# A change to a kernel

A Trainium2 kernel in raw Bass. Each change is traced through the code before it is run; then its result is given, and at the end why.

## The inputs

From the reference program:

~~~python
D_MODEL = 1024
BATCH = 1
SEQ = 1024
DEPTH = 2
N_MIXERS = 2
N_LRU_LAYERS = (DEPTH + 1) // 2
N_SB_LAYERS = DEPTH // 2
LRU_HEADS = max(4, D_MODEL // 64)
LRU_BLOCK = max(16, (((4 * D_MODEL) // 3) // LRU_HEADS) // 16 * 16)
LRU_WIDTH = LRU_HEADS * LRU_BLOCK
LRU_C = 8.0
CONV_WIDTH = 4
SB_HEAD_DIM = 64
SB_HEADS = max(4, D_MODEL // SB_HEAD_DIM)
SB_WIDTH = SB_HEADS * SB_HEAD_DIM
Q_BLOCK = 128
RMS_EPS = 1e-6
kernel_name = "hybrid_rglru_stickbreaking_trunk"
_drawn_inputs = setup_inputs
def setup_inputs(seed: int = 0) -> dict:
    key = jax.random.key(seed)
    ks = jax.random.split(key, 12)
    f32 = jnp.float32
    x = jax.random.normal(ks[0], (BATCH, SEQ, D_MODEL), f32)
    norm_g = 1.0 + 0.02 * jax.random.normal(ks[1], (DEPTH, D_MODEL), f32)
    final_norm_g = 1.0 + 0.02 * jax.random.normal(ks[2], (D_MODEL,), f32)
    lru_w_in = jax.random.normal(ks[3], (N_LRU_LAYERS, D_MODEL, 2 * LRU_WIDTH), f32) * D_MODEL ** -0.5
    lru_conv_w = jax.random.normal(ks[4], (N_LRU_LAYERS, CONV_WIDTH, LRU_WIDTH), f32) * CONV_WIDTH ** -0.5
    lru_conv_b = 0.01 * jax.random.normal(ks[5], (N_LRU_LAYERS, LRU_WIDTH), f32)
    lru_w_gates = jax.random.normal(ks[6], (N_LRU_LAYERS, LRU_HEADS, LRU_BLOCK, 2 * LRU_BLOCK), f32) * LRU_BLOCK ** -0.5
    lru_b_gates = 0.01 * jax.random.normal(ks[7], (N_LRU_LAYERS, LRU_HEADS, 2 * LRU_BLOCK), f32)
    u = jax.random.uniform(ks[8], (N_LRU_LAYERS, LRU_WIDTH), f32, minval=0.9, maxval=0.999)
    a0 = u ** (1.0 / LRU_C)
    lru_lambda = jnp.log(a0) - jnp.log1p(-a0)
    lru_w_out = jax.random.normal(ks[9], (N_LRU_LAYERS, LRU_WIDTH, D_MODEL), f32) * LRU_WIDTH ** -0.5
    sb_w_in = jax.random.normal(ks[10], (N_SB_LAYERS, D_MODEL, 4 * SB_WIDTH), f32) * D_MODEL ** -0.5
    sb_w_out = jax.random.normal(ks[11], (N_SB_LAYERS, SB_WIDTH, D_MODEL), f32) * SB_WIDTH ** -0.5
    return {"x": x, "norm_g": norm_g, "final_norm_g": final_norm_g,
            "lru_w_in": lru_w_in, "lru_conv_w": lru_conv_w, "lru_conv_b": lru_conv_b,
            "lru_w_gates": lru_w_gates, "lru_b_gates": lru_b_gates, "lru_lambda": lru_lambda,
            "lru_w_out": lru_w_out, "sb_w_in": sb_w_in, "sb_w_out": sb_w_out}
def setup_inputs(seed=0):
    import zlib
    import numpy as np
    out = dict(_drawn_inputs(seed))
    spreads = {}
    factors = {'norm_g': 3.594, 'final_norm_g': 2.784, 'lru_b_gates': 8.0}
    for name, (base, spread) in spreads.items():
        noise = np.random.default_rng([zlib.crc32(name.encode()), seed]).standard_normal(out[name].shape)
        drawn = base * np.exp(spread * noise) if base else spread * noise
        out[name] = __import__('jax').numpy.asarray(drawn.astype(out[name].dtype))
    for name, factor in factors.items():
        out[name] = (out[name] * factor).astype(out[name].dtype)
    return out
~~~

## The kernel

This version passes the check below. Parts that the changes do not touch are left out, as marked.

~~~python
import concourse.bass as bass
from concourse import mybir
from contextlib import ExitStack
P = 128
T = 1024
D = 1024
KD = D // P
HALF = 512
LRU = 1280
LT = LRU // P
GRP = 5
EPS = 1e-6
N_IN = 2 * LT
N_GATE = N_IN + 2 * KD
PAIRS = 8
HD = 64
N_QKV = N_GATE + PAIRS
N_OUT2 = N_QKV + 3 * PAIRS
N_ALL = N_OUT2 + KD
UNITS = 16
ROUNDS = 24
SCALE = HD ** -0.5
MASKED = -1e30
Y_POOL, Y_DVE = 5, 2
PAR_G, PAR_CW, PAR_CB, PAR_BR, PAR_BI, PAR_LAM, PAR_FG = 0, 16, 56, 66, 76, 86, 96
PAR = 104
def build(nc, xT, params, weights, w_gate, kept, out):
    F32, F32R, BF16 = mybir.dt.float32, mybir.dt.float32r, mybir.dt.bfloat16
    ALU, ACT = mybir.AluOpType, mybir.ActivationFunctionType
    ctx = ExitStack()
    with ctx:
        def sb(name, shape, dt=F32):
            return ctx.enter_context(nc.sbuf_tensor(name, shape, dt))
        def sem(name):
            return ctx.enter_context(nc.semaphore(name))
        class Count:
            def __init__(self, name, credit=0):
                self.sem, self.credit = sem(name), credit
            def after(self, t):
                return self.sem, t + 1 + self.credit
        split = sb("split", [P, 22 * T], F32R)
        h_hi, h_lo = split[:, 0:KD * T], split[:, KD * T:2 * KD * T]
        xb_hi, xb_lo = split[:, 16 * T:19 * T], split[:, 19 * T:22 * T]
        rows = sb("rows", [P, LT * T])
        w_stage = sb("w_stage", [P, D])
        w_hi = sb("w_hi", [P, 2, D], F32R)
        w_lo = sb("w_lo", [P, 2, D], F32R)
        scale = sb("scale", [P, T])
        par = sb("par", [P, PAR])
        tiny = sb("tiny", [P, 7, LT])
        ones = sb("ones", [P, 1])
        eps = sb("eps", [P, 1])
        zero = sb("zero", [P, 1])
        ident = sb("ident", [P, P])
        ident_b = sb("ident_b", [P, P], BF16)
        mask = sb("mask", [P, P], BF16)
        with ExitStack() as turn:
            def tb(name, shape, dt=F32):
                return turn.enter_context(nc.sbuf_tensor(name, shape, dt))
            gw_stage = tb("gw_stage", [P, 3 * 256])
            gw_hi = tb("gw_hi", [P, 3 * 256], F32R)
# ... lines 62 to 81 left out
        sq_buf = {0: (gated[:, 2, :], gated), 1: (gated[:, 2, :], gated), 2: (fin_sum[:, :], fin_sq)}
        ps = [ctx.enter_context(nc.psum_tensor(f"ps{i}", [P, T], F32)) for i in range(4)]
# ... lines 84 to 86 left out
        x1_loaded = [sem("x1_loaded0"), sem("x1_loaded1")]
        stored = sem("stored")
        act_step, dve_step, pool_step, decay_ready, consts = (
            sem("act_step"), sem("dve_step"), sem("pool_step"), sem("decay_ready"), sem("consts"))
        w_hi_ready, w_lo_ready, w_used = Count("w_hi_ready"), Count("w_lo_ready"), Count("w_used", 2)
        gw_hi_ready, gw_lo_ready = Count("gw_hi_ready"), Count("gw_lo_ready", 1)
        sq_ready, sq_added = Count("sq_ready"), Count("sq_added")
        sums_done, root_done, scale_ready = Count("sums_done"), Count("root_done"), Count("scale_ready")
        hhi_ready, hlo_ready = Count("hhi_ready"), Count("hlo_ready")
        taps_ready, conv_done = Count("taps_ready", 1), Count("conv_done", 1)
        xbhi_ready, xblo_ready = Count("xbhi_ready"), Count("xblo_ready", 2)
        gated_done, gsig_done, gsilu_done = Count("gated_done", 1), Count("gsig_done"), Count("gsilu_done")
        ri_done, ri_sig, root_ready, lru_done = Count("ri_done", 2), Count("ri_sig", 1), Count("root_ready"), Count("lru_done", 2)
        yhi_act, yhi_pool, ylo_pool, ylo_dve = Count("yhi_act"), Count("yhi_pool"), Count("ylo_pool"), Count("ylo_dve")
# ... lines 101 to 104 left out
        khi_done, klo_done, kdup_done = Count("khi_done"), Count("klo_done"), Count("kdup_done")
        vturn_done, vhi_done, vlo_done = Count("vturn_done"), Count("vhi_done"), Count("vlo_done")
        z_ready, sig_done, scan_done, att_done = Count("z_ready"), Count("sig_done"), Count("scan_done"), Count("att_done")
        turn_done, ahi_done, alo_done = Count("turn_done"), Count("ahi_done"), Count("alo_done", 2)
        av_done, opart_done, o_done = Count("av_done", 1), Count("opart_done"), Count("o_done", 2)
        ohi_ready, olo_ready = Count("ohi_ready"), Count("olo_ready")
        x2_done, gain_done, fin_dve, fin_pool = Count("x2_done", 2), Count("gain_done"), Count("fin_dve"), Count("fin_pool")
        credited = [w_used, gw_lo_ready, taps_ready, conv_done, xblo_ready, gated_done, ri_done, ri_sig, lru_done,
                    x1_done, pg_done, silu_done, alo_done, av_done, o_done, x2_done]
        class Chain:
            def __init__(self, eng, s):
                self.eng, self.s, self.base, self.k = eng, s, 0, 0
            def __call__(self, ins):
                self.k += 1
                ins.then_inc(self.s, 1)
                self.eng.wait_ge(self.s, self.base + self.k)
            def enter(self, i, per):
                self.start, self.per = self.base + self.k, per
                self.base, self.k = self.start + i * per, 0
            def leave(self, trips):
                assert self.k == self.per, (self.k, self.per)
                self.base, self.k = self.start + trips * self.per, 0
        def at(t, n=T):
            return slice(t * n, t * n + n)
        def dram_tile(src, t):
            return src[bass.ds(t, 1)].rearrange("a p n -> p (a n)")
        def y_col(c):
            return (c * T, (KD + c) * T) if c < KD else ((8 + c) * T, (10 + c) * T)
# ... lines 133 to 139 left out
        FILL = [1, 1, 2, 2, 2, 2, 2, 2, 2, 2, 2, 2, 2, 0, 0, 0]
        assert sum(FILL) == 3 * KD
        Q_AT, K_AT, V_AT = 4, 8, 12
        W_HI_AT = (Q_AT + 1, K_AT + 1, V_AT + 1)
        W_LO_AT = (Q_AT + 1, K_AT + 1, V_AT + 2), (Q_AT + 2, K_AT + 2, V_AT + 3)
        SPLIT_AT, OUT_AT = (0, 0, 1, 1, 2, 2, 3), (2, 3, 5, 7, 9, 11, 12)
        def left(u):
            return T - (PLAN[u % UNITS][2] + 1) * P
        block = ctx.enter_context(nc.Block())
        @block.sync
        def _(sp):
            def load_weights(n, width=D):
                sp.wait_ge(*w_lo_ready.after(n - 1))
                sp.dma_start(w_stage[:, 0:width], dram_tile(weights, n)[:, 0:width]).then_inc(w_loaded, 16)
            sp.dma_start(par[:, :], params).then_inc(par_loaded, 16)
            for k in range(KD):
                sp.dma_start(rows[:, at(k)], xT[k]).then_inc(x_loaded[k], 16)
                if k == 1:
                    sp.dma_start(w_stage[:, :], weights[0]).then_inc(w_loaded, 16)
            load_weights(1)
            with sp.Fori(0, 2) as g:
                for j in range(GRP):
                    J = g * GRP + j
                    sp.wait_ge(*gw_lo_ready.after(J - 1))
                    sp.dma_start(gw_stage[:, :], dram_tile(w_gate, J)).then_inc(gw_loaded, 16)
                    for m in range(2):
                        load_weights(J * 2 + m + 2)
            def residual_load(dt, q):
                sp.wait_ge(*x1_done.after(dt - 2))
                sp.dma_start(work[:, q, :], dram_tile(xT, dt)).then_inc(xs_loaded[q], 16)
            load_weights(N_IN + 2, GRP * P)
            sp.wait_ge(*lru_done.after(LT - 1))
            with sp.Fori(0, KD // 2 - 1) as i:
                for q in range(2):
                    dt = i * 2 + q
                    residual_load(dt, q)
                    for m in range(2):
                        load_weights(dt * 2 + m + N_IN + 3, GRP * P)
            residual_load(KD - 2, 0)
            load_weights(N_GATE - 1, GRP * P)
            load_weights(N_GATE)
            residual_load(KD - 1, 1)
            load_weights(N_GATE + 1)
            with sp.Fori(0, KD) as k:
                sp.wait_ge(*x1_done.after(k))
                sp.dma_start(dram_tile(kept, k), rows[:, bass.ts(k, T)]).then_inc(x1_kept, 16)
            with sp.Fori(N_GATE + 2, N_OUT2 + 2) as n:
                load_weights(n)
            sp.wait_ge(x1_kept, 16 * KD)
            sp.wait_ge(*olo_ready.after(PAIRS - 1))
            def last_loads(dt, q, more):
                sp.wait_ge(*x2_done.after(dt - 2))
                sp.dma_start(fin_x[:, q, :], dram_tile(kept, dt)).then_inc(x1_loaded[q], 16)
                if more:
                    load_weights(dt + N_OUT2 + 2)
            with sp.Fori(0, KD // 2 - 1) as i:
                for q in range(2):
                    last_loads(i * 2 + q, q, True)
            for q in range(2):
                last_loads(KD - 2 + q, q, False)
            for k in range(KD):
                sp.wait_ge(*(fin_pool.after(k // 4) if k % 4 == 3 else fin_dve.after(k - k // 4)))
                sp.dma_start(out[k], fin_out[:, k, :]).then_inc(stored, 16)
            sp.wait_ge(stored, 16 * KD)
        @block.gpsimd
        def _(pool):
            link = Chain(pool, pool_step)
            for c in credited:
                pool.sem_inc(c.sem, c.credit)
            nc.gpsimd.memset(ones[:, :], 1.0).then_inc(consts, 1)
            nc.gpsimd.memset(eps[:, :], EPS).then_inc(consts, 1)
            nc.gpsimd.memset(zero[:, :], 0.0).then_inc(consts, 1)
            nc.gpsimd.memset(taps[:, 0:4], 0.0).then_inc(consts, 1)
            link(nc.gpsimd.memset(ident[:, :], 0.0))
            nc.gpsimd.affine_select(out=ident[:, :], in_=ident[:, :], compare_op=ALU.not_equal, fill=1.0,
                                    base=0, pattern=[[-1, P]], channel_multiplier=1).then_inc(consts, 1)
            pool.wait_ge(consts, 5)
            nc.gpsimd.tensor_copy(ident_b[:, :], ident[:, :]).then_inc(consts, 1)
            link(nc.gpsimd.memset(mask[:, :], 0.0))
            nc.gpsimd.affine_select(out=mask[:, :], in_=mask[:, :], compare_op=ALU.is_ge, fill=MASKED,
                                    base=-1, pattern=[[-1, P]], channel_multiplier=1).then_inc(consts, 1)
            def low(dst, src, hi):
                return nc.gpsimd.tensor_tensor(dst, src, hi.bitcast(F32), ALU.subtract)
            def weight_lo(n, m, width=D):
                pool.wait_ge(*w_hi_ready.after(n))
                low(w_lo[:, m, 0:width], w_stage[:, 0:width], w_hi[:, m, 0:width]).then_inc(w_lo_ready.sem, 1)
            for n in range(2):
                weight_lo(n, n)
            with pool.Fori(0, 2) as g:
                for j in range(GRP):
                    J = g * GRP + j
# ... lines 231 to 254 left out
            def silu(p, m):
                pool.wait_ge(*bsig_done.after(p))
                nc.gpsimd.tensor_tensor(rows[:, at(p) if isinstance(p, int) else bass.ts(p, T)],
                                        rows[:, at(p) if isinstance(p, int) else bass.ts(p, T)], beta[:, m, :],
                                        ALU.mult).then_inc(silu_done.sem, 1)
# ... lines 260 to 267 left out
            def k_lower(p, s, h):
                pool.wait_ge(*khi_done.after(p))
                own = slice(h * HD, h * HD + HD)
                low(k_low[own, s, :], proj[own, :], k_pair[own, s, h, :]).then_inc(klo_done.sem, 1)
                pool.wait_ge(*klo_done.after(2 * p + h))
            def weight_lo_half(n, m, half):
                if half == 0:
                    pool.wait_ge(*w_hi_ready.after(n))
                ins = low(w_lo[:, m, at(half, HALF)], w_stage[:, at(half, HALF)], w_hi[:, m, at(half, HALF)])
                if half == 1:
                    ins.then_inc(w_lo_ready.sem, 1)
            def attend(p, u):
                lo = left(u)
                pool.wait_ge(*scan_done.after(p * UNITS + u))
                nc.gpsimd.tensor_tensor(beta[:, u % 2, lo:T], beta[:, u % 2, lo:T], fail[:, u % 2, lo + 1:T + 1],
                                        ALU.mult).then_inc(att_done.sem, 1)
            def pair(i, s, more):
                p = i * 2 + s
                for u in range(UNITS):
                    if u + 1 < UNITS:
                        attend(p, u + 1)
                    elif more:
                        attend(p + 1, 0)
                    if more and u in (K_AT + 3, K_AT + 4):
                        pool.wait_ge(*att_done.after(p * UNITS + u + 1))
                        k_lower(p + 1, 1 - s, u - K_AT - 3)
                    for half in range(2):
                        if more and u in W_LO_AT[half]:
                            c = 3 * s + W_LO_AT[half].index(u) + N_QKV + 5
                            weight_lo_half(i * 6 + c, c % 2, half)
            weight_lo(N_QKV + 2, 0)
            pool.wait_ge(*w_lo_ready.after(N_QKV + 2))
            k_lower(0, 0, 0)
            k_lower(0, 0, 1)
# ... lines 302 to 306 left out
                    pair(i, s, True)
            pair(PAIRS // 2 - 1, 0, True)
            pair(PAIRS // 2 - 1, 1, False)
            with pool.Fori(0, KD // 2 - 1) as i:
                for m in range(2):
                    weight_lo(i * 2 + m + N_OUT2 + 2, m)
            pool.wait_ge(*scale_ready.after(2))
            pool.wait_ge(*gain_done.after(KD - 1))
            for k in (3, 7):
                nc.gpsimd.tensor_tensor(fin_out[:, k, :], rows[:, at(k)], scale[:, :], ALU.mult).then_inc(fin_pool.sem, 1)
        @block.scalar
        def _(act):
            link = Chain(act, act_step)
            def weight_hi(n, m, width=D):
                act.wait_ge(w_loaded, (n + 1) * 16)
                act.wait_ge(*w_used.after(n - 2))
                nc.scalar.copy(w_hi[:, m, 0:width], w_stage[:, 0:width]).then_inc(w_hi_ready.sem, 1)
            def square(k, t):
                total, ring = sq_buf[t]
                if k >= 3:
                    act.wait_ge(*sq_added.after((KD - 1) * t + k - 3))
                dst = total if k == 0 else ring[:, k % 2, :]
                nc.scalar.activation(dst, rows[:, at(k)], ACT.Square).then_inc(sq_ready.sem, 1)
            def h_high(k, gain):
                nc.scalar.activation(h_hi[:, at(k)], rows[:, at(k)], ACT.Copy, scale=par[:, gain + k:gain + k + 1]).then_inc(hhi_ready.sem, 1)
            def root(t):
                act.wait_ge(*sums_done.after(t))
                nc.scalar.activation(scale[:, :], ps[2][:, :], ACT.Sqrt, bias=eps[:, :], scale=1.0 / D).then_inc(root_done.sem, 1)
            act.wait_ge(par_loaded, 16)
            link(nc.scalar.activation(tiny[:, 0, :], par[:, PAR_LAM:PAR_LAM + LT], ACT.Abs))
            link(nc.scalar.activation(tiny[:, 0, :], tiny[:, 0, :], ACT.Exp, scale=-1.0))
            for k in range(KD):
                act.wait_ge(x_loaded[k], 16)
                square(k, 0)
                h_high(k, PAR_G)
                if k == 2:
                    weight_hi(0, 0)
                if k == 5:
                    weight_hi(1, 1)
            act.wait_ge(consts, 5)
            root(0)
            def gates(J, j):
                act.wait_ge(*ri_done.after(J))
                act.wait_ge(*lru_done.after(J - 1))
                nc.scalar.activation(work[:, 1, :], ps[3][:, :], ACT.Sigmoid, bias=par[:, bass.ds(PAR_BI + J, 1)])
                ins = nc.scalar.activation(work[:, 0, :], ps[2][:, :], ACT.Sigmoid, bias=par[:, bass.ds(PAR_BR + J, 1)])
                ins.then_inc(ri_sig.sem, 1)
                act.wait_ge(*ri_sig.after(J))
                nc.scalar.activation(work[:, 3, :], work[:, 0, :], ACT.Exp, scale=tiny[:, 6, bass.ds(J, 1)])
                link(nc.scalar.activation(work[:, 0, :], work[:, 0, :], ACT.Tanh, scale=tiny[:, 5, bass.ds(J, 1)]))
                nc.scalar.activation(work[:, 2, :], work[:, 0, :], ACT.Sqrt).then_inc(root_ready.sem, 1)
            act.wait_ge(decay_ready, 1)
            with act.Fori(0, 2) as g:
                link.enter(g, GRP)
                for j in range(GRP):
                    J = g * GRP + j
                    weight_hi(J * 2 + 2, 0)
                    act.wait_ge(*conv_done.after(J))
                    act.wait_ge(*ri_done.after(J - 1 if j == 0 else J - 2))
                    nc.scalar.copy(xb_hi[:, at(j % 3)], conv[:, j % 3, :]).then_inc(xbhi_ready.sem, 1)
                    weight_hi(J * 2 + 3, 1)
                    act.wait_ge(*gated_done.after(J))
# ... lines 369 to 381 left out
            for i in range(KD // 2):
# ... lines 383 to 394 left out
                weight_hi(n + 3, 1, last)
            act.wait_ge(*w_used.after(N_GATE - 1))
            for k in range(GRP, KD):
                h_high(k, PAR_G + KD)
            weight_hi(N_GATE + 2, 0)
            root(1)
            weight_hi(N_GATE + 3, 1)
            def gate_sigmoid(p, m):
                act.wait_ge(*pg_done.after(p))
                act.wait_ge(*silu_done.after(p - 2))
                nc.scalar.activation(beta[:, m, :], rows[:, at(p) if isinstance(p, int) else bass.ts(p, T)], ACT.Sigmoid).then_inc(bsig_done.sem, 1)
            gate_sigmoid(0, 0)
            gate_sigmoid(1, 1)
            with act.Fori(1, PAIRS // 2) as i:
# ... lines 409 to 423 left out
            def v_high(p, s):
                act.wait_ge(*vturn_done.after(p))
                nc.scalar.copy(v_pair[:, s, :, :, 0:HD], ps[0][:, :].rearrange("p (k h d) -> p k h d", k=KD, h=2)).then_inc(vhi_done.sem, 1)
            def sigmoids(p, u, free=True):
                lo = left(u)
                U = p * UNITS + u
# ... lines 430 to 442 left out
            def o_high(p):
                act.wait_ge(*o_done.after(p * KD + KD - 1))
                nc.scalar.copy(h_hi[:, at(p)], rows[:, at(p)]).then_inc(ohi_ready.sem, 1)
            def pair(i, s, more):
                p = i * 2 + s
                for u, h, b, r, n in PLAN:
                    act.wait_ge(*av_done.after(p * UNITS + u - 1))
                    for x in range(n):
                        cnt, bank = min(4, b + 1 - 4 * x), (r + x) % 2
                        act.wait_ge(*turn_done.after(p * ROUNDS + r + x))
                        nc.scalar.copy(att[:, 4 * x:4 * x + cnt, 0, :],
                                       ps[2][:, bank * HALF:bank * HALF + cnt * P].rearrange("p (k n) -> p k n", k=cnt)).then_inc(ahi_done.sem, 1)
                    if u + 2 < UNITS:
                        sigmoids(p, u + 2)
                    elif more:
                        sigmoids(p + 1, u + 2 - UNITS)
                    if u % 2 == 0 and u > 0:
                        o_second(p, u // 2 - 1)
                    if more and u == Q_AT + 1:
                        q_high(p + 1, 1 - s)
                    if more and u == K_AT + 1:
                        k_high(p + 1, 1 - s)
                    if more and u in W_HI_AT:
                        c = 3 * s + W_HI_AT.index(u) + N_QKV + 5
                        weight_hi(i * 6 + c, c % 2)
                    if more and u == V_AT + 2:
                        v_high(p + 1, 1 - s)
                    if u == UNITS - 1:
                        o_second(p, KD - 1)
                    if not more and u == 0:
                        act.wait_ge(*w_used.after(N_OUT2 - 1))
                    for c in range(PAIRS - 1):
                        if not more and u == SPLIT_AT[c]:
                            o_high(c)
# ... lines 477 to 484 left out
            with act.Fori(0, PAIRS // 2 - 1) as i:
                for s in range(2):
                    pair(i, s, True)
            pair(PAIRS // 2 - 1, 0, True)
            pair(PAIRS // 2 - 1, 1, False)
            o_high(PAIRS - 1)
            for dt in range(KD):
                if dt < KD - 2:
                    weight_hi(N_OUT2 + dt + 2, dt % 2)
                act.wait_ge(*x2_done.after(dt))
                square(dt, 2)
                nc.scalar.activation(rows[:, at(dt)], rows[:, at(dt)], ACT.Copy, scale=par[:, PAR_FG + dt:PAR_FG + dt + 1]).then_inc(gain_done.sem, 1)
            root(2)
        @block.vector
        def _(dve):
            link = Chain(dve, dve_step)
            dve.wait_ge(act_step, 2)
            e, s_, s2, acc, z, kappa, kappa2 = (tiny[:, i, :] for i in range(7))
            link(nc.vector.tensor_scalar(s_, e, 2.0, None, ALU.add))
# ... lines 504 to 512 left out
            link(nc.vector.scalar_tensor_tensor(kappa, acc, 8.0, z, ALU.mult, ALU.add))
            nc.vector.tensor_scalar(kappa2, kappa, -2.0, None, ALU.mult).then_inc(decay_ready, 1)
            def low(dst, src, hi):
                return nc.vector.tensor_tensor(dst, src, hi.bitcast(F32), ALU.subtract)
            def add_square(k, t):
                dve.wait_ge(*sq_ready.after(KD * t + k))
                if k > 1:
                    dve.wait_ge(*sq_added.after((KD - 1) * t + k - 2))
                total, ring = sq_buf[t]
                nc.vector.tensor_tensor(total, total, ring[:, k % 2, :], ALU.add).then_inc(sq_added.sem, 1)
            def h_lower(k, gain, t):
                dve.wait_ge(*hhi_ready.after(KD * t + k))
                nc.vector.scalar_tensor_tensor(h_lo[:, at(k)], rows[:, at(k)], par[:, gain + k:gain + k + 1],
                                               h_hi[:, at(k)].bitcast(F32), ALU.mult, ALU.subtract).then_inc(hlo_ready.sem, 1)
            def invert(t):
                dve.wait_ge(*root_done.after(t))
                nc.vector.reciprocal(scale[:, :], scale[:, :]).then_inc(scale_ready.sem, 1)
            for k in range(KD):
                if k:
                    add_square(k, 0)
                h_lower(k, PAR_G, 0)
            invert(0)
            def recur(J, j):
# ... lines 536 to 543 left out
                dve.wait_ge(*gsilu_done.after(J))
                nc.vector.tensor_tensor(rows[:, bass.ts(J, T)], th, gated[:, j % 3, :], ALU.mult).then_inc(lru_done.sem, 1)
            dve.wait_ge(*scale_ready.after(0))
            dve.wait_ge(consts, 5)
            with dve.Fori(0, 2) as g:
                link.enter(g, GRP * 8)
                for j in range(GRP):
                    J = g * GRP + j
# ... lines 552 to 602 left out
            def scaled(n):
                dve.wait_ge(*w_used.after(n))
                nc.vector.tensor_tensor(proj[:, :], ps[0][:, :], scale[:, :], ALU.mult).then_inc(proj_done.sem, 1)
# ... lines 606 to 617 left out
            def v_low(p, s):
                dve.wait_ge(*vhi_done.after(p))
                low(v_pair[:, s, :, :, HD:P], ps[0][:, :].rearrange("p (k h d) -> p k h d", k=KD, h=2),
                    v_pair[:, s, :, :, 0:HD]).then_inc(vlo_done.sem, 1)
            def products(p, u):
                lo = left(u)
                dve.wait_ge(*sig_done.after(p * UNITS + u))
                keys = fail[:, u % 2, lo:T][:, ::-1]
                nc.vector.tensor_tensor_scan(keys, keys, zero[:, :].to_broadcast([P, T - lo]), 1.0, ALU.mult, ALU.add).then_inc(scan_done.sem, 1)
            def o_lower(p):
                dve.wait_ge(*ohi_ready.after(p))
                low(h_lo[:, at(p)], rows[:, at(p)], h_hi[:, at(p)]).then_inc(olo_ready.sem, 1)
# ... lines 630 to 639 left out
            def pair(i, s, more):
                p = i * 2 + s
                for u, h, b, r, n in PLAN:
                    if u + 1 < UNITS:
                        products(p, u + 1)
                    elif more:
                        products(p + 1, 0)
                    for x in range(n):
                        cnt, bank = min(4, b + 1 - 4 * x), (r + x) % 2
                        dve.wait_ge(*ahi_done.after(p * ROUNDS + r + x))
                        low(att[:, 4 * x:4 * x + cnt, 1, :],
                            ps[2][:, bank * HALF:bank * HALF + cnt * P].rearrange("p (k n) -> p k n", k=cnt),
                            att[:, 4 * x:4 * x + cnt, 0, :]).then_inc(alo_done.sem, 1)
                    if u % 2 == 0 and u > 0:
                        o_join(p, u // 2 - 1)
                    if more and u in (Q_AT, K_AT, V_AT + 1):
                        kind = (Q_AT, K_AT, V_AT + 1).index(u)
                        if kind == 1:
                            dve.wait_ge(*qlo_done.after(p + 1))
                        if kind == 2:
                            dve.wait_ge(*klo_done.after(2 * p + 3))
                        scaled(i * 6 + 3 * s + 3 + kind + N_QKV)
                    if more and u == Q_AT + 2:
                        q_low(p + 1, 1 - s)
                    if more and u == K_AT + 2:
                        k_double(p + 1, 1 - s)
                    if more and u == V_AT + 3:
                        v_low(p + 1, 1 - s)
                    if u == UNITS - 1:
                        o_join(p, KD - 1)
                    for c in range(PAIRS - 1):
                        if not more and u == SPLIT_AT[c]:
                            o_lower(c)
# ... lines 673 to 684 left out
                    pair(i, s, True)
                link.leave(PAIRS // 2 - 1)
            pair(PAIRS // 2 - 1, 0, True)
            pair(PAIRS // 2 - 1, 1, False)
            o_lower(PAIRS - 1)
            dve.wait_ge(*olo_ready.after(PAIRS - 1))
            for dt in range(KD):
                dve.wait_ge(*w_used.after(N_OUT2 + dt))
                dve.wait_ge(x1_loaded[dt % 2], 16 * (dt // 2 + 1))
                nc.vector.tensor_tensor(rows[:, at(dt)], ps[dt % 2][:, :], fin_x[:, dt % 2, :], ALU.add).then_inc(x2_done.sem, 1)
                if dt:
                    add_square(dt, 2)
            invert(2)
            dve.wait_ge(*scale_ready.after(2))
            dve.wait_ge(*gain_done.after(KD - 1))
            for k in (0, 1, 2, 4, 5, 6):
                nc.vector.tensor_tensor(fin_out[:, k, :], rows[:, at(k)], scale[:, :], ALU.mult).then_inc(fin_dve.sem, 1)
        @block.tensor
        def _(pe):
            def sums(t):
                pe.wait_ge(*sq_added.after((KD - 1) * (t + 1) - 1))
                for half in range(2):
                    ins = nc.tensor.matmul(ps[2][:, at(half, HALF)], ones[:, :].to_broadcast([P, P]), sq_buf[t][0][:, at(half, HALF)],
                                           start=True, stop=True)
                ins.then_inc(sums_done.sem, 1)
            def tile_product(dst, wh, wl, hi, lo, first, last):
                for s in range(2):
                    cols = at(s, HALF)
                    nc.tensor.matmul(dst[:, cols], wh, split[:, hi + s * HALF:hi + s * HALF + HALF], start=first, stop=False)
                    nc.tensor.matmul(dst[:, cols], wh, split[:, lo + s * HALF:lo + s * HALF + HALF], start=False, stop=False)
                for s in range(2):
                    ins = nc.tensor.matmul(dst[:, at(s, HALF)], wl, split[:, hi + s * HALF:hi + s * HALF + HALF], start=False, stop=last)
                return ins
            def chunk(m, c, dst):
                return tile_product(dst, w_hi[:, m, at(c, P)], w_lo[:, m, at(c, P)], c * T, (KD + c) * T, c == 0, c == KD - 1)
            def project(n, m, dst, ready=None):
                pe.wait_ge(*w_lo_ready.after(n))
                for c in range(KD):
                    if ready is not None:
                        pe.wait_ge(*ready(c))
                    ins = chunk(m, c, dst)
                ins.then_inc(w_used.sem, 1)
            def gate_products(J, j):
                pe.wait_ge(*gw_lo_ready.after(J))
                pe.wait_ge(*ri_sig.after(J - 1))
                pe.wait_ge(*xblo_ready.after(J + 1 if j < GRP - 1 else J))
                slots = [s for s in range(3) if 0 <= j - 1 + s < GRP]
                for s in slots:
                    src = (j - 1 + s) % 3
                    for o in range(2):
                        w = slice(s * 256 + o * P, s * 256 + o * P + P)
                        ins = tile_product(ps[2 + o], gw_hi[:, w], gw_lo[:, w], (16 + src) * T, (19 + src) * T,
                                           s == slots[0], s == slots[-1])
                ins.then_inc(ri_done.sem, 1)
            pe.wait_ge(consts, 5)
            for g in range(2):
                for j in range(GRP):
                    J = g * GRP + j
                    pe.wait_ge(*taps_ready.after(J - 1))
                    project(J * 2, 0, ps[0], hlo_ready.after if J == 0 else None)
                    if J == 0:
                        sums(0)
                    pe.wait_ge(*gated_done.after(J - 1))
                    project(J * 2 + 1, 1, ps[1])
                    if j > 0:
                        gate_products(J - 1, j - 1)
                    if j == GRP - 1:
                        gate_products(J, j)
            with pe.Fori(0, KD // 2) as i:
                for m in range(2):
                    for q in range(2):
                        n = i * 4 + 2 * m + q + N_IN
                        pe.wait_ge(*w_lo_ready.after(n))
                        if m == 0:
                            pe.wait_ge(*x1_done.after(i * 2 + q - 2))
                        for c5 in range(GRP):
                            c = m * GRP + c5
                            if q == 0:
                                pe.wait_ge(*(ylo_pool.after(c) if c < LT - Y_DVE else ylo_dve.after(c - LT + Y_DVE)))
                            ins = tile_product(ps[q], w_hi[:, q, at(c5, P)], w_lo[:, q, at(c5, P)], *y_col(c), c == 0, c == LT - 1)
                        ins.then_inc(w_used.sem, 1)
            pe.wait_ge(*x1_done.after(KD - 2))
            project(N_GATE, 0, ps[0], lambda c: hlo_ready.after(KD + c))
            sums(1)
            pe.wait_ge(*x1_done.after(KD - 1))
            project(N_GATE + 1, 1, ps[1])
            with pe.Fori(1, PAIRS // 2) as i:
                for m in range(2):
                    pe.wait_ge(*pg_done.after(i * 2 + m - 2))
                    project(i * 2 + m + N_GATE, m, ps[m])
            def turn_v(p):
                pe.wait_ge(*proj_done.after(p * 3 + 2))
                for k in range(KD):
                    ins = nc.tensor.transpose(ps[0][:, at(k, P)], proj[:, at(k, P)], ident[:, :])
                ins.then_inc(vturn_done.sem, 1)
            def fill(i, s, u):
                p = i * 2 + s + 1
                for x in range(sum(FILL[:u]), sum(FILL[:u + 1])):
                    kind, ch = divmod(x, KD)
                    c = 3 * s + 3 + kind + N_QKV
                    if ch == 0:
                        pe.wait_ge(*w_lo_ready.after(i * 6 + c))
                        pe.wait_ge(*(vlo_done.after(p - 1) if kind == 0 else proj_done.after(p * 3 + kind - 1)))
                    ins = chunk(c % 2, ch, ps[0])
                    if ch == KD - 1:
                        ins.then_inc(w_used.sem, 1)
# ... lines 791 to 830 left out
            def pair(i, s, more):
                p = i * 2 + s
                for u, h, b, r, n in PLAN:
                    turn(p, u, h, b, r, n)
                    if u + 2 < UNITS or more:
                        pe.wait_ge(*sig_done.after(p * UNITS + u + 1))
                        if u + 2 < UNITS:
                            scores(p, s, u + 2)
                        else:
                            scores(p + 1, 1 - s, u + 2 - UNITS)
                    if more:
                        fill(i, s, u)
                    if more and u == V_AT + 2:
                        turn_v(p + 1)
                    if not more and u in OUT_AT:
                        if u == OUT_AT[0]:
                            pe.wait_ge(*w_lo_ready.after(N_OUT2))
                            pe.wait_ge(*vlo_done.after(PAIRS - 1))
                        pe.wait_ge(*olo_ready.after(OUT_AT.index(u)))
                        chunk(0, OUT_AT.index(u), ps[0])
                    if not more and u == UNITS - 1:
                        pe.wait_ge(*w_lo_ready.after(N_OUT2 + 1))
                        pe.wait_ge(*sig_done.after(p * UNITS + UNITS - 1))
                        chunk(1, 0, ps[1])
                    values(p, s, u, h, b, r, n)
# ... lines 856 to 870 left out
            pair(PAIRS // 2 - 1, 1, False)
            for c in range(1, KD - 1):
                chunk(1, c, ps[1])
            pe.wait_ge(*olo_ready.after(PAIRS - 1))
            for m in range(2):
                chunk(m, KD - 1, ps[m]).then_inc(w_used.sem, 1)
            with pe.Fori(1, KD // 2) as i:
                for q in range(2):
                    pe.wait_ge(*x2_done.after(i * 2 + q - 2))
                    project(i * 2 + q + N_OUT2, q, ps[q])
            sums(2)
def kernel(**inputs):
    import numpy as np
    import concourse.bacc as bacc
    from concourse.bass_utils import run_bass_kernel_spmd
    a = {k: np.asarray(v) for k, v in inputs.items()}
    def cols(v):
        return v.reshape(-1, P).T
    heads, blk = a["lru_w_gates"].shape[1], a["lru_w_gates"].shape[2]
    bg = a["lru_b_gates"][0]
    params = np.concatenate(
        [cols(a["norm_g"][0]), cols(a["norm_g"][1])] + [cols(a["lru_conv_w"][0, t]) for t in range(4)]
        + [cols(a["lru_conv_b"][0]), cols(np.ascontiguousarray(bg[:, :blk]).reshape(-1)),
           cols(np.ascontiguousarray(bg[:, blk:]).reshape(-1)), cols(a["lru_lambda"][0]), cols(a["final_norm_g"])], axis=1)
    full = np.zeros((2, LRU, LRU), np.float32)
    for h in range(heads):
        s = slice(h * blk, h * blk + blk)
        full[0, s, s] = a["lru_w_gates"][0, h, :, :blk]
        full[1, s, s] = a["lru_w_gates"][0, h, :, blk:]
    w_gate = np.zeros((LT, P, 3, 2, P), np.float32)
    for t in range(LT):
        for s in range(3):
            if 0 <= t - 1 + s < LT:
                w_gate[t, :, s] = full[:, (t - 1 + s) * P:(t + s) * P, t * P:(t + 1) * P].transpose(1, 0, 2)
    w_gate = w_gate.reshape(LT, P, 3 * 256)
    def tiles(w, chunks):
        k, n = w.shape
        return w.reshape(k // (P * chunks), chunks, P, n // P, P).transpose(3, 0, 2, 1, 4).reshape(n // P, -1, P, chunks * P)
    wi = tiles(a["lru_w_in"][0], KD)[:, 0]
    wi = np.stack([wi[:LT], wi[LT:]], axis=1).reshape(N_IN, P, D)
    wo = tiles(a["lru_w_out"][0], GRP).reshape(KD // 2, 2, 2, P, GRP * P).transpose(0, 2, 1, 3, 4).reshape(2 * KD, P, GRP * P)
    wo = np.concatenate([wo, np.zeros((2 * KD, P, D - GRP * P), np.float32)], axis=2)
    sbw = tiles(a["sb_w_in"][0], KD)[:, 0].reshape(4, KD, P, D).transpose(1, 0, 2, 3).reshape(4 * KD, P, D)
    sbo = tiles(a["sb_w_out"][0], KD)[:, 0]
    weights = np.concatenate([wi, wo, sbw[3::4], sbw.reshape(KD, 4, P, D)[:, :3].reshape(3 * KD, P, D), sbo], axis=0)
    host = {"xT": np.ascontiguousarray(a["x"][0].T).reshape(KD, P, T), "params": params, "weights": weights, "w_gate": w_gate}
    nc = bacc.Bacc("TRN2", target_bir_lowering=False, num_devices=1)
    arrays, args = {}, []
    for name, v in host.items():
        v = np.ascontiguousarray(v)
        arrays[f"in_{name}"] = v
        args.append(nc.dram_tensor(f"in_{name}", v.shape, mybir.dt.from_np(v.dtype), kind="ExternalInput").ap())
    out = nc.dram_tensor("out_dram", (KD, P, T), mybir.dt.float32, kind="ExternalOutput").ap()
    kept = nc.dram_tensor("kept_x1", (KD, P, T), mybir.dt.float32, kind="Internal").ap()
    build(nc, *args, kept, out)
    r = run_bass_kernel_spmd(nc, [arrays], core_ids=[0])
    return r.results[0]["out_dram"].reshape(D, T).T.reshape(1, T, D)
~~~

## The check

Each version is built for the chip and then run in the instruction-level simulator with its race detector on. The run must end, and the outputs must be finite and agree with the reference within bounds. A version can fail by a data race, a semaphore race, a deadlock, NaN or inf, wrong values, a read of memory that it has not written, or a refusal by the build. The simulator fills memory that was never written with NaN and refuses most reads of bytes that still belong to an earlier tile.

## Change 1, to the kernel above

~~~diff
--- before.py
+++ after.py
@@ -52,6 +52,7 @@
         eps = sb("eps", [P, 1])
         zero = sb("zero", [P, 1])
         ident = sb("ident", [P, P])
+        rstd = sb("rstd", [P, KD])
         ident_b = sb("ident_b", [P, P], BF16)
         mask = sb("mask", [P, P], BF16)
         with ExitStack() as turn:
@@ -91,7 +92,8 @@
         w_hi_ready, w_lo_ready, w_used = Count("w_hi_ready"), Count("w_lo_ready"), Count("w_used", 2)
         gw_hi_ready, gw_lo_ready = Count("gw_hi_ready"), Count("gw_lo_ready", 1)
         sq_ready, sq_added = Count("sq_ready"), Count("sq_added")
-        sums_done, root_done, scale_ready = Count("sums_done"), Count("root_done"), Count("scale_ready")
+        sums_done, root_done, rstd_ready, rstd_spread, scale_ready = (
+            Count("sums_done"), Count("root_done"), Count("rstd_ready"), Count("rstd_spread"), Count("scale_ready"))
         hhi_ready, hlo_ready = Count("hhi_ready"), Count("hlo_ready")
         taps_ready, conv_done = Count("taps_ready", 1), Count("conv_done", 1)
         xbhi_ready, xblo_ready = Count("xbhi_ready"), Count("xblo_ready", 2)
@@ -108,6 +110,7 @@
         turn_done, ahi_done, alo_done = Count("turn_done"), Count("ahi_done"), Count("alo_done", 2)
         av_done, opart_done, o_done = Count("av_done", 1), Count("opart_done"), Count("o_done", 2)
         ohi_ready, olo_ready = Count("ohi_ready"), Count("olo_ready")
+        half_used, half_x2, half_sq, half_gain = Count("half_used"), Count("half_x2"), Count("half_sq"), Count("half_gain")
         x2_done, gain_done, fin_dve, fin_pool = Count("x2_done", 2), Count("gain_done"), Count("fin_dve"), Count("fin_pool")
         credited = [w_used, gw_lo_ready, taps_ready, conv_done, xblo_ready, gated_done, ri_done, ri_sig, lru_done,
                     x1_done, pg_done, silu_done, alo_done, av_done, o_done, x2_done]
@@ -197,9 +200,11 @@
                     last_loads(i * 2 + q, q, True)
             for q in range(2):
                 last_loads(KD - 2 + q, q, False)
-            for k in range(KD):
-                sp.wait_ge(*(fin_pool.after(k // 4) if k % 4 == 3 else fin_dve.after(k - k // 4)))
-                sp.dma_start(out[k], fin_out[:, k, :]).then_inc(stored, 16)
+            for half in range(2):
+                for k in (0, 1, 3, 2):
+                    sp.wait_ge(*(fin_pool.after(half) if k == 3 else fin_dve.after(3 * half + k)))
+                    sp.dma_start(out[2 * k:2 * k + 2].rearrange("k p n -> p k n")[:, :, at(half, HALF)],
+                                 fin_out[:, 2 * k:2 * k + 2, at(half, HALF)]).then_inc(stored, 16)
             sp.wait_ge(stored, 16 * KD)
         @block.gpsimd
         def _(pool):
@@ -310,10 +315,13 @@
             with pool.Fori(0, KD // 2 - 1) as i:
                 for m in range(2):
                     weight_lo(i * 2 + m + N_OUT2 + 2, m)
-            pool.wait_ge(*scale_ready.after(2))
-            pool.wait_ge(*gain_done.after(KD - 1))
-            for k in (3, 7):
-                nc.gpsimd.tensor_tensor(fin_out[:, k, :], rows[:, at(k)], scale[:, :], ALU.mult).then_inc(fin_pool.sem, 1)
+            for half in range(2):
+                cols = at(half, HALF)
+                pool.wait_ge(*scale_ready.after(2 + half))
+                pool.wait_ge(*half_gain.after(half))
+                x = rows[:, (KD - 2) * T:KD * T].rearrange("p (k n) -> p k n", k=2)[:, :, cols]
+                rms = scale[:, cols].rearrange("p (a n) -> p a n", a=1).to_broadcast([P, 2, HALF])
+                nc.gpsimd.tensor_tensor(fin_out[:, KD - 2:KD, cols], x, rms, ALU.mult).then_inc(fin_pool.sem, 1)
         @block.scalar
         def _(act):
             link = Chain(act, act_step)
@@ -331,7 +339,10 @@
                 nc.scalar.activation(h_hi[:, at(k)], rows[:, at(k)], ACT.Copy, scale=par[:, gain + k:gain + k + 1]).then_inc(hhi_ready.sem, 1)
             def root(t):
                 act.wait_ge(*sums_done.after(t))
-                nc.scalar.activation(scale[:, :], ps[2][:, :], ACT.Sqrt, bias=eps[:, :], scale=1.0 / D).then_inc(root_done.sem, 1)
+                nc.scalar.activation(rstd[:, :], ps[3][:, 0:KD], ACT.Sqrt, bias=eps[:, :], scale=1.0 / D).then_inc(root_done.sem, 1)
+            def keep_scale(t):
+                act.wait_ge(*rstd_spread.after(t))
+                nc.scalar.copy(scale[:, :], ps[2][:, :]).then_inc(scale_ready.sem, 1)
             act.wait_ge(par_loaded, 16)
             link(nc.scalar.activation(tiny[:, 0, :], par[:, PAR_LAM:PAR_LAM + LT], ACT.Abs))
             link(nc.scalar.activation(tiny[:, 0, :], tiny[:, 0, :], ACT.Exp, scale=-1.0))
@@ -345,6 +356,7 @@
                     weight_hi(1, 1)
             act.wait_ge(consts, 5)
             root(0)
+            keep_scale(0)
             def gates(J, j):
                 act.wait_ge(*ri_done.after(J))
                 act.wait_ge(*lru_done.after(J - 1))
@@ -399,6 +411,7 @@
             weight_hi(N_GATE + 2, 0)
             root(1)
             weight_hi(N_GATE + 3, 1)
+            keep_scale(1)
             def gate_sigmoid(p, m):
                 act.wait_ge(*pg_done.after(p))
                 act.wait_ge(*silu_done.after(p - 2))
@@ -488,13 +501,23 @@
             pair(PAIRS // 2 - 1, 0, True)
             pair(PAIRS // 2 - 1, 1, False)
             o_high(PAIRS - 1)
-            for dt in range(KD):
+            for dt in range(KD - 1):
                 if dt < KD - 2:
                     weight_hi(N_OUT2 + dt + 2, dt % 2)
                 act.wait_ge(*x2_done.after(dt))
                 square(dt, 2)
                 nc.scalar.activation(rows[:, at(dt)], rows[:, at(dt)], ACT.Copy, scale=par[:, PAR_FG + dt:PAR_FG + dt + 1]).then_inc(gain_done.sem, 1)
-            root(2)
+            act.wait_ge(*sq_added.after(3 * KD - 6))
+            for half in range(2):
+                x2 = rows[:, (KD - 1) * T + half * HALF:(KD - 1) * T + half * HALF + HALF]
+                act.wait_ge(*half_x2.after(half))
+                nc.scalar.activation(fin_sq[:, 1, at(half, HALF)], x2, ACT.Square).then_inc(half_sq.sem, 1)
+                nc.scalar.activation(x2, x2, ACT.Copy, scale=par[:, PAR_FG + KD - 1:PAR_FG + KD]).then_inc(half_gain.sem, 1)
+                act.wait_ge(*sums_done.after(2 + half))
+                tok = slice(half * KD // 2, (half + 1) * KD // 2)
+                nc.scalar.activation(rstd[:, tok], ps[3][:, tok], ACT.Sqrt, bias=eps[:, :], scale=1.0 / D).then_inc(root_done.sem, 1)
+                act.wait_ge(*rstd_spread.after(2 + half))
+                nc.scalar.copy(scale[:, at(half, HALF)], ps[2][:, at(half, HALF)]).then_inc(scale_ready.sem, 1)
         @block.vector
         def _(dve):
             link = Chain(dve, dve_step)
@@ -526,7 +549,7 @@
                                                h_hi[:, at(k)].bitcast(F32), ALU.mult, ALU.subtract).then_inc(hlo_ready.sem, 1)
             def invert(t):
                 dve.wait_ge(*root_done.after(t))
-                nc.vector.reciprocal(scale[:, :], scale[:, :]).then_inc(scale_ready.sem, 1)
+                nc.vector.reciprocal(rstd[:, :], rstd[:, :]).then_inc(rstd_ready.sem, 1)
             for k in range(KD):
                 if k:
                     add_square(k, 0)
@@ -688,25 +711,51 @@
             pair(PAIRS // 2 - 1, 1, False)
             o_lower(PAIRS - 1)
             dve.wait_ge(*olo_ready.after(PAIRS - 1))
-            for dt in range(KD):
+            for dt in range(KD - 1):
                 dve.wait_ge(*w_used.after(N_OUT2 + dt))
                 dve.wait_ge(x1_loaded[dt % 2], 16 * (dt // 2 + 1))
                 nc.vector.tensor_tensor(rows[:, at(dt)], ps[dt % 2][:, :], fin_x[:, dt % 2, :], ALU.add).then_inc(x2_done.sem, 1)
                 if dt:
                     add_square(dt, 2)
-            invert(2)
-            dve.wait_ge(*scale_ready.after(2))
-            dve.wait_ge(*gain_done.after(KD - 1))
-            for k in (0, 1, 2, 4, 5, 6):
-                nc.vector.tensor_tensor(fin_out[:, k, :], rows[:, at(k)], scale[:, :], ALU.mult).then_inc(fin_dve.sem, 1)
+            def last_x2(half):
+                cols = at(half, HALF)
+                dve.wait_ge(*half_used.after(half))
+                dve.wait_ge(x1_loaded[1], 16 * (KD // 2))
+                nc.vector.tensor_tensor(rows[:, (KD - 1) * T + half * HALF:(KD - 1) * T + half * HALF + HALF], ps[1][:, cols],
+                                        fin_x[:, 1, cols], ALU.add).then_inc(half_x2.sem, 1)
+            def last_invert(half):
+                tok = slice(half * KD // 2, (half + 1) * KD // 2)
+                dve.wait_ge(*root_done.after(2 + half))
+                nc.vector.reciprocal(rstd[:, tok], rstd[:, tok]).then_inc(rstd_ready.sem, 1)
+            def finish(half, pairs):
+                cols = at(half, HALF)
+                dve.wait_ge(*rstd_spread.after(2 + half))
+                dve.wait_ge(*gain_done.after(KD - 2))
+                for k in pairs:
+                    x = rows[:, 2 * k * T:2 * k * T + 2 * T].rearrange("p (k n) -> p k n", k=2)[:, :, cols]
+                    rms = ps[2][:, cols].rearrange("p (a n) -> p a n", a=1).to_broadcast([P, 2, HALF])
+                    nc.vector.tensor_tensor(fin_out[:, 2 * k:2 * k + 2, cols], x, rms, ALU.mult).then_inc(fin_dve.sem, 1)
+            last_x2(0)
+            last_invert(0)
+            finish(0, (0,))
+            last_x2(1)
+            finish(0, (1, 2))
+            last_invert(1)
+            finish(1, (0, 1, 2))
         @block.tensor
         def _(pe):
             def sums(t):
                 pe.wait_ge(*sq_added.after((KD - 1) * (t + 1) - 1))
-                for half in range(2):
-                    ins = nc.tensor.matmul(ps[2][:, at(half, HALF)], ones[:, :].to_broadcast([P, P]), sq_buf[t][0][:, at(half, HALF)],
+                total = sq_buf[t][0]
+                for k in range(KD):
+                    ins = nc.tensor.matmul(ps[3][:, k:k + 1], total[:, at(k, P)], ones[:, :], start=True, stop=True)
+                ins.then_inc(sums_done.sem, 1)
+            def spread(t, blocks=range(KD)):
+                pe.wait_ge(*rstd_ready.after(t))
+                for k in blocks:
+                    ins = nc.tensor.matmul(ps[2][:, at(k, P)], rstd[:, k:k + 1].to_broadcast([P, P]), ident[:, :],
                                            start=True, stop=True)
-                ins.then_inc(sums_done.sem, 1)
+                ins.then_inc(rstd_spread.sem, 1)
             def tile_product(dst, wh, wl, hi, lo, first, last):
                 for s in range(2):
                     cols = at(s, HALF)
@@ -717,9 +766,11 @@
                 return ins
             def chunk(m, c, dst):
                 return tile_product(dst, w_hi[:, m, at(c, P)], w_lo[:, m, at(c, P)], c * T, (KD + c) * T, c == 0, c == KD - 1)
-            def project(n, m, dst, ready=None):
+            def project(n, m, dst, ready=None, midway=None):
                 pe.wait_ge(*w_lo_ready.after(n))
                 for c in range(KD):
+                    if midway is not None and c == KD // 2:
+                        midway()
                     if ready is not None:
                         pe.wait_ge(*ready(c))
                     ins = chunk(m, c, dst)
@@ -745,7 +796,7 @@
                     if J == 0:
                         sums(0)
                     pe.wait_ge(*gated_done.after(J - 1))
-                    project(J * 2 + 1, 1, ps[1])
+                    project(J * 2 + 1, 1, ps[1], midway=lambda: spread(0) if J == 0 else None)
                     if j > 0:
                         gate_products(J - 1, j - 1)
                     if j == GRP - 1:
@@ -767,7 +818,7 @@
             project(N_GATE, 0, ps[0], lambda c: hlo_ready.after(KD + c))
             sums(1)
             pe.wait_ge(*x1_done.after(KD - 1))
-            project(N_GATE + 1, 1, ps[1])
+            project(N_GATE + 1, 1, ps[1], midway=lambda: spread(1))
             with pe.Fori(1, PAIRS // 2) as i:
                 for m in range(2):
                     pe.wait_ge(*pg_done.after(i * 2 + m - 2))
@@ -874,11 +925,36 @@
             pe.wait_ge(*olo_ready.after(PAIRS - 1))
             for m in range(2):
                 chunk(m, KD - 1, ps[m]).then_inc(w_used.sem, 1)
-            with pe.Fori(1, KD // 2) as i:
+            with pe.Fori(1, KD // 2 - 1) as i:
                 for q in range(2):
                     pe.wait_ge(*x2_done.after(i * 2 + q - 2))
                     project(i * 2 + q + N_OUT2, q, ps[q])
-            sums(2)
+            pe.wait_ge(*x2_done.after(KD - 4))
+            project(N_ALL - 2, 0, ps[0])
+            def half_sums(half):
+                pe.wait_ge(*sq_added.after(3 * KD - 5))
+                pe.wait_ge(*half_sq.after(half))
+                for k in range(half * KD // 2, (half + 1) * KD // 2):
+                    nc.tensor.matmul(ps[3][:, k:k + 1], fin_sum[:, at(k, P)], ones[:, :], start=True, stop=False)
+                    ins = nc.tensor.matmul(ps[3][:, k:k + 1], fin_sq[:, 1, at(k, P)], ones[:, :], start=False, stop=True)
+                ins.then_inc(sums_done.sem, 1)
+            pe.wait_ge(*x2_done.after(KD - 3))
+            pe.wait_ge(*w_lo_ready.after(N_ALL - 1))
+            for half in range(2):
+                cols = at(half, HALF)
+                for c in range(KD):
+                    if half == 1 and c == 3:
+                        half_sums(0)
+                    if half == 1 and c == 6:
+                        spread(2, range(KD // 2))
+                    m_hi = h_hi[:, c * T + half * HALF:c * T + half * HALF + HALF]
+                    m_lo = h_lo[:, c * T + half * HALF:c * T + half * HALF + HALF]
+                    nc.tensor.matmul(ps[1][:, cols], w_hi[:, 1, at(c, P)], m_hi, start=c == 0, stop=False)
+                    nc.tensor.matmul(ps[1][:, cols], w_hi[:, 1, at(c, P)], m_lo, start=False, stop=False)
+                    ins = nc.tensor.matmul(ps[1][:, cols], w_lo[:, 1, at(c, P)], m_hi, start=False, stop=c == KD - 1)
+                ins.then_inc(half_used.sem, 1)
+            half_sums(1)
+            spread(3, range(KD // 2, KD))
 def kernel(**inputs):
     import numpy as np
     import concourse.bacc as bacc
~~~

### Trace

1. The diff, hunk by hunk.
- New SBUF tensor `rstd` [128, 8] fp32, 32 bytes per partition.
- New counters `rstd_ready`, `rstd_spread`, all without credit.
- New counters `half_used`, `half_x2`, `half_sq`, `half_gain`.
- SP: eight stores of two `fin_out` tiles by half, waiting on `fin_dve`/`fin_pool`.
- Pool: per half, `fin_out[:, 6:8]` from `rows` and `scale`.
- ACT: `root` reads `ps[3][:, 0:8]` into `rstd`; `keep_scale` copies `ps[2]` to `scale`, called after `root(0)` and after `weight_hi(N_GATE + 3, 1)`.
- ACT tail: tile 7 by halves; Square, gain Copy, Sqrt, copy.
- DVE: `invert` works on `rstd`; the tail becomes `last_x2`, `last_invert`, `finish`, which reads `ps[2]`.
- PE: `sums` writes `ps[3][:, k]`, `spread` writes `ps[2]`, `project` gains `midway`; the last projection runs by halves with `half_sums` and `spread`.

2. Banks. Each `ps[i]` is [128, 1024] fp32, two banks; columns 0:512 are the first, 512:1024 the second. `ps[3][:, 0:8]` lies wholly in the first bank of `ps[3]`.

3. First norm, t = 0. Is there a cycle between `keep_scale(0)` on ACT and `spread(0)` on PE? `spread(0)` sits midway in `project(1, 1, ps[1])`, which needs `w_lo_ready.after(1)`; `weight_hi(1, 1)` is issued at k == 5, ahead of `root(0)`. `rstd_ready` comes from `invert(0)`, which needs only `root_done`, and that needs `sums(0)`, issued on PE before that projection. `gated_done.after(-1)` equals the credit of 1. The chain has no loop. The lambda parses as `spread(0) if J == 0 else None`, so it spreads once.

4. Operands. `total[:, at(k, P)]` is a [128, 128] fp32 stationary with a one-column moving `ones`; the output holds one token per partition. In `spread`, out[m, n] = sum over p of `rstd[p, k]` times `ident[p, n]` = `rstd[n, k]`, token 128k + n on every partition, which is the layout `scale` had. `ident` is covered by `pe.wait_ge(consts, 5)`. Each matmul has `start=True`, clearing bits and keeping data, so neighbouring columns survive. Pool reads SBUF only; `finish` has one PSUM input. On a legality limit for one-column fp32 matmuls the Trainium skill does not say.

5. Next writers of `ps[2]` and `ps[3]` after t = 0: `gate_products(0, 0)` comes after `project(2, ...)`, which needs `weight_hi(2, 0)`, issued on ACT after `keep_scale(0)`, and after `taps_ready.after(0)`, from the DVE loop entered behind `scale_ready.after(0)`. The lines that raise `taps_ready` are left out; the printed DVE wait closes the read of `ps[2]`. At t = 1, `project(N_GATE + 2)` needs `weight_hi(N_GATE + 2, 0)`, issued before `root(1)`; `invert(1)` lies in left-out lines.

6. Tail counts. `sq_added` rises 7 per norm; t = 2 now gives k = 1..6, total 20. `half_sums` waits `after(19)` = 20, the complete sum of tiles 0..6. ACT waits `after(18)` = 19, the add of k = 5, last reader of `fin_sq[:, 1]`; the overwrite by Square is ordered. `sums_done`, `root_done`, `rstd_ready`, `rstd_spread`, `scale_ready` stand at 2 and reach 3 and 4, matching `after(2 + half)`. `gain_done.after(6)` = 7 matches dt 0..6. `x1_loaded[1]` at 64 is the load of dt = 7. `fin_dve` order is half 0 pairs 0,1,2 then half 1, matching `3 * half + k`. `stored` reaches 8 × 16 = 128. All agree.

7. Tail progress. PE half 0 raises `half_used` to 1; DVE `last_x2(0)`, ACT Square, `half_sq` 1; PE at c == 3 `half_sums(0)`; ACT Sqrt; DVE `last_invert(0)`; PE at c == 6 `spread(2)`; DVE `finish(0, (0,))`; PE ends half 1; the same chain repeats for half 1. Every wait has a producer that is reachable, so no deadlock. `ps[1]` half 0 is read by DVE while PE writes half 1, a different bank; the overwrite of tile 5's data waits `x2_done.after(5)`.

8. Does anything keep two engines off the first bank of `ps[2]` after `spread(2)`? ACT:
`act.wait_ge(*rstd_spread.after(2 + half))` then `nc.scalar.copy(scale[:, at(half, HALF)], ps[2][:, at(half, HALF)])`.
DVE `finish`: `dve.wait_ge(*rstd_spread.after(2 + half))`, `dve.wait_ge(*gain_done.after(KD - 2))`, then a multiply with `rms = ps[2][:, cols]`.
For half 0 both wait for `rstd_spread` ≥ 3. `gain_done` ≥ 7 was raised in the dt loop, long before the copy. `finish` never waits on `scale_ready`, and the copy waits on nothing from `fin_dve`. DVE arrives directly from `last_invert(0)`, ACT directly from its Sqrt; one increment releases both onto columns 0:512, all 128 partitions. The Trainium skill, "PSUM — Partial Sum Buffer", states that two engines on one bank and quadrant at once collide, ScalarE read with VectorE read included, with wrong data for the readers. For half 1 the same occurs on the second bank at `rstd_spread` ≥ 4. This is an unordered PSUM bank conflict on every schedule.

9. A second place: ACT Square reads `x2`, and the next ACT instruction rewrites `x2` in place with no wait between. The same pairing stands in the dt loop on `rows[:, at(dt)]`; it is write after read on a strict FIFO queue, not the stale read-after-write case. Lower concern.

10. `ps[3]` first bank: Sqrt of half 0 reads columns 0:4; `half_sums(1)` writes 4:8 after PE's wait on `rstd_ready` ≥ 3, which follows that Sqrt. Ordered. Inside `half_sums` each group closes before the next `start=True`, so no partial sum is lost. `rstd[:, 4:8]` is written while `spread(2)` reads 0:4, disjoint SBUF bytes.

11. Pool reads `rows` tiles 6 and 7. Tile 7 is covered by `half_gain`; tile 6's gain Copy has no direct wait by Pool, but `scale_ready` ≥ 3 comes from a later ACT instruction, and ACT's queue is FIFO. Possible flag, below step 8. Whether `fin_out` shares bytes with `split`, still read by PE for half 1 while `finish(0, (0,))` writes, depends on left-out lines.

12. Weighing. Counts, shapes and progress close. The certain fault is step 8: ACT's copy and DVE's `finish` read the same bank of `ps[2]` with no semaphore between them. Steps 9 and 11 would be of the same class. The forecast is a data race in the form of a PSUM bank conflict in the final norm.

Verdict before the run: it fails with a data race (chance of passing: 30 in 100).

### Result

The version failed with a data race.

~~~text
PsumBankConflict: PSUM bank conflict (core 0): DVE READ(ps2) and the earlier Activation READ(ps2) both use PSUM bank 4, partitions 0-31, and nothing orders them: the earlier instruction is Activation instruction #785 and engine DVE is only synchronized with Activation instructions through #784.
Prior Instruction I-2591 : ACT TensorCopy wait:S[rstd_spread]>=3 out=[dt.float32@scale_set:[[1024, 128], [1, 512]]] in=[dt.float32@ps2_set:[[1024, 128], [1, 512]]]  update:S[scale_ready]++1
Current Instruction I-4290 : DVE TensorTensor wait:S[gain_done]>=7 out=[dt.float32@fin_out_set:[[8192, 128], [1024, 2], [1, 512]]] in=[dt.float32@rows_set:[[10240, 128], [1024, 2], [1, 512]], dt.float32@ps2_set:[[1024, 128], [0, 2], [1, 512]]] op=AluOpType.mult  update:S[fin_dve]++1
  F
~~~

## Trying a fix

Step 8 found this fault: ACT #785, the copy at `rstd_spread` >= 3, and DVE's `finish` multiply, I-4290, both read `ps2` bank 4, while DVE is synchronized only through #784. `finish` must also await the copy's `scale_ready` increment, for both halves.

~~~diff
--- before.py
+++ after.py
@@ -731,4 +731,5 @@
                 cols = at(half, HALF)
                 dve.wait_ge(*rstd_spread.after(2 + half))
+                dve.wait_ge(*scale_ready.after(2 + half))
                 dve.wait_ge(*gain_done.after(KD - 2))
                 for k in pairs:
~~~

`scale_ready` reaches 3 and 4 exactly when the two half copies complete, so each `finish` reads its bank afterwards. Each half's copy needs nothing from the `finish` of that half, so no cycle appears; while DVE reads half 0, later ACT and PE work on `ps2` uses the other bank. The count is already used by Pool. What remains is a hidden fault in the tail, such as `fin_out` sharing bytes in left-out lines, which looks unlikely. Chance of passing: 88 in 100.

The patched version passed the check.

The pass bears out that the missing order between ACT's copy and DVE's read was the fault. The message names half 0 only; that half 1 has the same fault is read from the code. The patched version was not run on a chip. It cures the fault and keeps the PSUM operand, giving up the overlap of the two reads. "`finish` must also await" is too strong: the copy could instead wait on `fin_dve`. The kept `rstd_spread` wait is now implied. The forecast's `fin_out` remark guessed at left-out lines.

## Why change 1 failed

The rule is from the Trainium skill, "PSUM — Partial Sum Buffer": two engines must not access one bank and quadrant at once, even read against read. Before the change only ACT's `root` read `ps[2]` here; DVE's final multiplies read `scale` in SBUF. A chip would be harmed when the reads overlap: the page reports `PSUM_COLLISION`, status 1004, and mostly wrong data for colliding readers.

The trace in hindsight. Step 8 decided it.

Step 10 has one false phrase: "`rstd[:, 4:8]` is written while `spread(2)` reads 0:4". That Sqrt waits for `sums_done` ≥ 4, raised by `half_sums(1)`, which PE runs after `spread(2)`, so the write follows the read. The counts of step 6 recount correctly: 20, 19, 7, 64, 128.

The patched version keeps the lines doubted in steps 4, 9 and 11: the one-column matmuls, the in-place Copy after Square, Pool's read of tile 6 and the early writes to `fin_out`. The build and the simulator accept them, which settles nothing about the chip. Steps 5 and 11 rested on left-out lines.

To carry over. When a change gives a PSUM result a second reader on another engine, check that any two of their reads that share a bank and quadrant are ordered: for instance, one waits on the other's completion, or reads an SBUF copy behind that copy's semaphore. Reads of different banks or different quadrants need no such order. A shared wait on the producing matmul releases both onto the same bank and quadrant together.
